# A change to a kernel

A Trainium2 kernel in raw Bass. Each change is traced through the code before it is run; then its result is given, and at the end why.

## The inputs

From the reference program:

~~~python
D_MODEL = 1024
BATCH = 1
SEQ = 256
DEPTH = 1
PLE_DIM = 256
N_DIFF_HEADS = 8
DIFF_HEAD_DIM = 64
DIFF_V_DIM = 2 * DIFF_HEAD_DIM
N_RET_HEADS = 4
RET_KEY_DIM = 128
RET_VAL_DIM = 2 * RET_KEY_DIM
D_FF = 4 * D_MODEL
Q_BLOCK = 128
RET_CHUNK = 128
EPS = 1e-6
DIFF_QK_W = N_DIFF_HEADS * 2 * DIFF_HEAD_DIM
DIFF_V_W = N_DIFF_HEADS * DIFF_V_DIM
RET_QK_W = N_RET_HEADS * RET_KEY_DIM
RET_V_W = N_RET_HEADS * RET_VAL_DIM
IN_SPLITS = (DIFF_QK_W, DIFF_QK_W, DIFF_V_W,
             RET_QK_W, RET_QK_W, RET_V_W, RET_V_W,
             D_MODEL, D_MODEL)
D_IN = sum(IN_SPLITS)
D_MIX = D_MODEL
MLA_HEADS = 8
MLA_NOPE = 64
MLA_ROPE = 32
MLA_V = 64
MLA_Q_RANK = 384
MLA_KV_RANK = 256
ROPE_BASE = 10000.0
MOBA_HEADS = 8
MOBA_HEAD_DIM = 64
MOBA_BLOCK = 256
MOBA_TOPK = 3
D_FF_2 = 2816
FFN_RES = 0.5
NEG_INF = -1e30
IN_SPLITS_2 = (MLA_Q_RANK, MLA_KV_RANK, MLA_ROPE,
             MOBA_HEADS * MOBA_HEAD_DIM, MOBA_HEADS * MOBA_HEAD_DIM, MOBA_HEADS * MOBA_HEAD_DIM)
def setup_inputs(seed=0):
    out = dict(first_inputs(seed))
    for name, value in second_inputs(seed + 1).items():
        if name != "x":
            out[name + "_2"] = value
    return out
def setup_inputs(seed=0):
    import zlib
    import numpy as np
    out = dict(_drawn_inputs(seed))
    spreads = {}
    factors = {'g_mix': 2.747,
     'lam_k1': 4.012,
     'lam_q2': 4.191,
     'g_diff_sub': 6.138,
     'g_ret_sub': 8.0,
     'g_mlp': 3.106,
     'g_ple': 200.0,
     'ffn1_norm_2': 6.52,
     'mix_norm_2': 6.453,
     'mla_q_norm_2': 8.0,
     'mla_kv_norm_2': 8.0,
     'ffn2_norm_2': 7.572,
     'final_norm_2': 20.45}
    for name, (base, spread) in spreads.items():
        noise = np.random.default_rng([zlib.crc32(name.encode()), seed]).standard_normal(out[name].shape)
        drawn = base * np.exp(spread * noise) if base else spread * noise
        out[name] = __import__('jax').numpy.asarray(drawn.astype(out[name].dtype))
    for name, factor in factors.items():
        out[name] = (out[name] * factor).astype(out[name].dtype)
    return out
~~~

## The kernel

This version passes the check below. Parts that the changes do not touch are left out, as marked.

~~~python
import math
from contextlib import ExitStack
import numpy as np
import concourse.bass as bass
from concourse import mybir
P = 128
D, TB, SEQ = 1024, 2, 256
KT = D // P
EPS = 1e-6
BIG = 1e30
RAW_SLOTS, HI_SLOTS = 6, 4
UNIT = 2048
HALF = 512
LINE = 2048
WARM = (7, 4)
CUT = 640
DH, DHD = 8, 64
RH, RK, RV = 4, 128, 256
DFF = 4096
LAM_INIT = 0.8 - 0.6 * math.exp(-0.3 * 0)
# ... lines 21 to 26 stand in the diff
MQ = NOPE + ROPE
UNITS = [("in", 32), ("bd", 4), ("br", 4), ("out", 4), ("ff", 32), ("pl", 1), ("pg", 4),
         ("f1", 33), ("in2", 10), ("uq", 2), ("ukv", 1), ("o2", 4), ("f2", 33)]
U0, _n = {}, 0
for _name, _count in UNITS:
    U0[_name] = _n
    _n += _count
N_UNITS = _n
IN2 = [(0, QR), (QR, KVR + ROPE), (QR + KVR + ROPE, 512), (QR + KVR + ROPE + 512, 512),
       (QR + KVR + ROPE + 1024, 512)]
O2_ROWS = (2, 3, 0, 1)
CB_IN2, CB_UQ, CB_UKV = IN_CB, IN_CB + len(IN2), IN_CB + len(IN2) + 2
ACC = {name: n for n, name in enumerate(["bd", "br", "out", "ff", "pg", "f1", "o2", "f2"])}
NORMS = ["mix", "mlp", "ple", "mid", "ffn1", "mix2", "ffn2", "final"]
NORM_X = {"mlp": "out", "ple": "ff", "mid": "pg", "mix2": "f1", "ffn2": "o2", "final": "f2"}
SQ = {item: n for n, item in enumerate(
    [(name, tb) for name in NORMS[:3] for tb in range(TB)]
    + [(name, tb) for tb in range(TB) for name in ("mid", "ffn1")]
    + [(name, tb) for name in NORMS[5:] for tb in range(TB)])}
def unit_width(u):
# ... lines 47 to 53 left out
def work_batches():
# ... lines 55 to 73 left out
    order += [("f1", i, tb) for i in range(FF2 // SUB) for tb in range(TB)]
# ... lines 75 to 83 left out
    order += [("f2", i, tb) for i in range(FF2 // SUB) for tb in range(TB)]
    return {name: n for n, name in enumerate(order)}
def score_maps():
# ... lines 87 to 93 left out
    return {name: n for n, name in enumerate(order)}
WB, SM = work_batches(), score_maps()
SRC = {name: 4 * n for n, name in enumerate(["ya", "m", "final"])}
GAIN = {"c": 32, "final": 48}
X_SUM = {"mlp": "out", "ple": "ff", "ffn1": "pg", "mix2": "f1", "ffn2": "o2"}
X_HALF = {name: TB * n for n, name in enumerate(X_SUM)}
COLUMN = {"mix": 0, "mlp": 32, "ple": 40, "ffn1": 48, "mid": 56, "mix2": 64, "ffn2": 72, "yr": 80}
BLOCKS = 4
# ... lines 102 to 114 left out
def two_blocks(nc, x_d, p_d, g_mix, w_in, lam_q1, lam_k1, lam_q2, lam_k2, g_diff, g_ret, w_bd, w_br, w_out,
# ... lines 116 to 120 left out
    at = [-(-nc.sbuf_base // 128) * 128]
    named = {}
    def sb(name, shape, dt=f32, where=None):
        size = (2 if dt == bf16 else 4) * int(np.prod(shape[1:]))
        if where is None:
            where = at[0]
            at[0] += -(-size // 32) * 32
        named[name] = where
        return nc.alloc_sbuf_tensor_at(name, shape, dt, offset=where)
    ss = sb("ss", [P, 2 * len(NORMS)])
    rs = sb("rs", [P, 2 * len(NORMS)])
    ms = sb("ms", [P, 2 * len(NORMS)])
    rs2 = sb("rs2", [P, TB])
    nhalf = sb("nhalf", [P, 16])
    lam_s = sb("lam_s", [P, 4])
    neglam = sb("neglam", [P, 1])
    ssy, msy, rsy = (sb(n, [P, TB * DH]) for n in ("ssy", "msy", "rsy"))
    ssr, msr, rsr = (sb(n, [P, TB * RH]) for n in ("ssr", "msr", "rsr"))
    ssc, msc, rsc = (sb(n, [P, 4]) for n in ("ssc", "msc", "rsc"))
    mn = sb("mn", [P, 32, TB])
# ... lines 141 to 147 stand in the diff
    w_hi = [sb(f"w_hi{s}", [P, UNIT], f32r) for s in range(HI_SLOTS)]
    hA = [sb(f"hA_{s}", [P, KT, SEQ], f32r) for s in ("hi", "lo")]
    hB = [sb(f"hB_{s}", [P, KT, SEQ], f32r) for s in ("hi", "lo")]
    x = sb("x", [P, TB, D])
    src = sb("src", [P, TB, D])
    gain = sb("gain", [P, D])
    g_rows = [sb(f"g_rows{n}", [32, P], f32, named["gain"] + 4 * P * n) for n in range(3)]
    gd = sb("gd", [P, P], f32, named["gain"] + 4 * HALF)
    junk = sb("junk", [P, D], bf16)
    masks = sb("masks", [P, P + 2 * 384])
    ident, mask, negdist = masks[:, 0:P], masks[:, P:P + 384], masks[:, P + 384:P + 768]
    vjunk = sb("vjunk", [P, P], bf16)
    rjunk = sb("rjunk", [P, RV], bf16)
    rsm = sb("rsm", [P, 32, TB])
    arena = -(-at[0] // 512) * 512
    def lay(start, *parts):
        out = []
        for name, shape, *dt in parts:
            out.append(sb(name, shape, dt[0] if dt else f32, start))
            start += -(-4 * int(np.prod(shape[1:])) // 32) * 32
        assert start <= nc.sbuf_usable_end, (name, start)
        return out
    qaT, kaT, va, qrT, krT, vr, gr, ga, yr, sT0, sT1 = lay(
        arena, ("qaT", [P, DH, SEQ]), ("kaT", [P, DH, SEQ]), ("va", [P, TB, D]), ("qrT", [P, RH, SEQ]),
        ("krT", [P, RH, SEQ]), ("vr", [P, TB, D]), ("gr", [P, TB, D]), ("ga", [P, TB, D]),
        ("yr", [P, TB, D]), ("sT0", [P, 384]), ("sT1", [P, 384]))
    (gg,) = lay(arena, ("gg", [P, TB, D]))
# ... lines 175 to 180 left out
    fT0, fT1, act_r, act_f, pl_s, sg, pT0, pT1, p_sb, gain_mid = lay(
        arena, ("fT_hi", [P, 4, SEQ], f32r), ("fT_lo", [P, 4, SEQ], f32r), ("act_r", [P, TB, HALF]),
        ("act_f", [P, TB, HALF]), ("pl_s", [P, TB, D]), ("sg", [P, TB, D]),
        ("pT_hi", [P, 2, SEQ], f32r), ("pT_lo", [P, 2, SEQ], f32r), ("p_sb", [P, TB, 256]), ("gain_mid", [P, D]))
    fT, pT = [fT0, fT1], [pT0, pT1]
    (mix_t,) = lay(named["va"], ("mix_t", [P, TB, D]))
    (mq_tm, mk_tm, mv, mqT, mkT, cq, ckv, q_tm, k_tm, v_tm, qT, kT, pos_k, posdist, kr) = lay(
        arena, ("mq_tm", [P, TB, 512]), ("mk_tm", [P, TB, 512]), ("mv", [P, TB, 512]), ("mqT", [P, 4, SEQ]),
        ("mkT", [P, 4, SEQ]), ("cq", [P, TB, QR]), ("ckv", [P, TB, KVR + ROPE]),
        ("q_tm", [P, TB, MH, MQ]), ("k_tm", [P, TB, MH, MQ]), ("v_tm", [P, TB, MH, MV]),
        ("qT", [MQ, MH, SEQ]), ("kT", [MQ, MH, SEQ]), ("pos_k", [P, SEQ]), ("posdist", [P, 384]),
        ("kr", [P, TB, ROPE]))
    (cT0,), (cT1,) = (lay(named[where], (name, [P, 5, SEQ], f32r)) for where, name in (("qT", "cT_hi"), ("kT", "cT_lo")))
    cT = [cT0, cT1]
    (rope_t, rot_t) = lay(named["kr"] + 4 * TB * ROPE, ("rope_t", [P, TB, ROPE]), ("rot_t", [P, TB, MH, ROPE]))
    cos2, sin2, ang, turns_ = lay(named["rot_t"] + 4 * TB * MH * ROPE, ("cos2", [P, TB, ROPE]), ("sin2", [P, TB, ROPE]),
                                  ("ang", [P, TB, 16]), ("turns_", [P, TB, 16]))
    pos_ki, pos_qi, pos_q, freq = lay(named["turns_"] + 4 * TB * 16, ("pos_ki", [P, SEQ], i32), ("pos_qi", [P, TB], i32),
                                      ("pos_q", [P, TB]), ("freq", [P, 16]))
    (xg,) = lay(named["qT"], ("xg", [P, TB, D]))
    ctx = ExitStack()
    bank = [ctx.enter_context(nc.psum_tensor(f"bank{i}", [P, HALF], f32)) for i in range(8)]
    acc = lambda tb, c: bank[2 * tb + c]
    proj = lambda cb, tb: bank[2 * (cb % 2) + tb]
# ... lines 205 to 210 stand in the diff
        return sems[name]
    raw_in = [sem(f"raw_in{s}") for s in range(RAW_SLOTS)]
    first_in = [sem(f"first_in{n}") for n in range(6)]
    zeros_ready = sem("zeros_ready")
    first_hi, first_lo = sem("first_hi"), sem("first_lo")
    nhalf_ready, act_warm = sem("nhalf_ready"), sem("act_warm")
    hi_ready = sem("hi_ready")
    lo_ready = sem("lo_ready")
    unit_used = sem("unit_used")
    x_in = [sem(f"x_in{n}") for n in range(4)]
    p_in, ident_in, mask_in, lam_in, gd_in = (sem(n) for n in ("p_in", "ident_in", "mask_in", "lam_in", "gd_in"))
    gain_in, mid_in = sem("gain_in"), sem("mid_in")
    g_in = [sem(f"g_in{n}") for n in range(3)]
    g_zero, g_turned, g_ready = sem("g_zero"), sem("g_turned"), sem("g_ready")
    half_sum, norm_lo = sem("half_sum"), sem("norm_lo")
    rs2_ready = sem("rs2_ready")
    decay_in, pos_in = [sem("decay_in0"), sem("decay_in1")], sem("pos_in")
    square_sum = sem("square_sum")
    rstd_ready = sem("rstd_ready")
# ... lines 230 to 233 left out
    split_hi = sem("split_hi")
    proj_done, proj_out = sem("proj_done"), sem("proj_out")
    acc_done, acc_out = sem("acc_done"), sem("acc_out")
    up_done, act_ready, up_out = sem("up_done"), sem("act_ready"), sem("up_out")
    score_done, score_out = sem("score_done"), sem("score_out")
    bias_ready = sem("bias_ready")
    exp_ready = sem("exp_ready")
    comb_ready = sem("comb_ready")
    ysq, rsq = sem("ysq"), sem("rsq")
    ystd, rstd_r, cstd = sem("ystd"), sem("rstd_r"), sem("cstd")
    gates_ready = sem("gates_ready")
    yr_src = sem("yr_src")
    lam_prod, lam_exp = sem("lam_prod"), sem("lam_exp")
    pl_done, pl_out, pg_sig = sem("pl_done"), sem("pl_out"), sem("pg_sig")
    csq, c_src = sem("csq"), sem("c_src")
    pos_ready, ang_ready, trig_ready = sem("pos_ready"), sem("ang_ready"), sem("trig_ready")
    rot_ready, kr_ready = sem("rot_ready"), sem("kr_ready")
    heads_done = sem("heads_done")
    heads_out = [sem("heads_out0"), sem("heads_out1")]
# ... lines 253 to 259 stand in the diff
    block = ctx.enter_context(nc.Block())
    @block.sync
    def _(sp):
        def load(u, pieces, turns=0):
            if u >= RAW_SLOTS:
                sp.wait_ge(unit_used, u - RAW_SLOTS + 1 + 12 * turns)
            for dst, w in pieces:
                sp.dma_start(dst, w).then_inc(raw_in[u % RAW_SLOTS], 16)
        def narrow(u, w, kt0, n, c0, cols, turns=0):
            view = unit_view(raw[u % RAW_SLOTS], n, cols)
            h = -(-n // 2)
            load(u, [(view[:, a:b, :], w[(kt0 + a) * P:(kt0 + b) * P, bass.ds(c0, cols)]
                      .rearrange("(t p) n -> p t n", p=P)) for a, b in ((0, h), (h, n))], turns)
        def wide(u, w, row0, turns=0):
            view = unit_view(raw[u % RAW_SLOTS], 2, D)
            load(u, [(view[:, j, :], w[bass.ds(row0 + j * P, P), :]) for j in range(2)], turns)
        def gate_up(u, w_g, w_u, kt0, c0, turns=0):
            view = unit_view(raw[u % RAW_SLOTS], 4, 2 * SUB)
            load(u, [(view[:, :, s * SUB:(s + 1) * SUB], w[kt0 * P:(kt0 + 4) * P, bass.ds(c0, SUB)]
                      .rearrange("(t p) n -> p t n", p=P)) for s, w in enumerate((w_g, w_u))], turns)
# ... lines 280 to 320 left out
        def gated(u, w_g, w_u, w_d):
            for j in range(2):
                gate_up(u + j, w_g, w_u, 4 * j, 0)
            def step(i, r=0, turns=0):
                v = u + 2 + 3 * (i - 1)
                for j in range(2):
                    gate_up(v + j, w_g, w_u, 4 * j, r * (4 * SUB) + i * SUB, turns)
                wide(v + 2, w_d, r * (4 * SUB) + (i - 1) * SUB, turns)
# ... lines 329 to 332 left out
            step(FF2 // SUB - 1)
            wide(u + 32, w_d, FF2 - SUB)
        gated(U0["f1"], w_g1, w_u1, w_d1)
        for n, (c0, cols) in enumerate(IN2):
            for j in range(2):
                narrow(U0["in2"] + 2 * n + j, w_in2, 4 * j, 4, c0, cols)
# ... lines 339 to 341 left out
        for n, j in enumerate(O2_ROWS):
            wide(U0["o2"] + n, w_out2, 2 * j * P)
        gated(U0["f2"], w_g2, w_u2, w_d2)
        sp.wait_ge(scaled, 1)
# ... lines 346 to 349 left out
    def rows_of(name):
# ... lines 351 to 355 left out
        if kind in ("ff", "f1", "f2"):
            tb, k0, n, pair = name[2], 0 if kind == "ff" else 2 * (name[1] % 2), 4 if kind == "ff" else 2, fT
        elif kind == "cq":
            tb, k0, n, pair = name[1], 0, 3, cT
        else:
            tb, k0, n, pair = name[1], 4 * name[2], 4, hB if kind in ("ya", "m", "ple") else hA
        return ([t[:, k0:k0 + n, tb * P:(tb + 1) * P] for t in pair],
                b[:, 0:n * P].rearrange("p (k t) -> p k t", t=P))
    def rotate(engine, link, v, out, t, cos, sin):
        half = ROPE // 2
        link(engine.tensor_tensor(t[..., 0:half], v[..., half:ROPE], sin[..., 0:half], ALU.mult))
        link(engine.tensor_tensor(t[..., half:ROPE], v[..., 0:half], sin[..., half:ROPE], ALU.mult))
        link(engine.tensor_tensor(out, v, cos, ALU.mult))
        return engine.tensor_tensor(out, out, t, ALU.add)
    @block.tensor
    def _(pe):
        def product(outs, h, kt, tb, u, col):
            hi, lo = (t[:, kt, tb * P:(tb + 1) * P] for t in h)
            spans = [(o, slice(col + n * HALF, col + n * HALF + o.shape[-1])) for n, o in enumerate(outs)]
            part = {"hi": w_hi[u % HI_SLOTS], "lo": w_lo[u % RAW_SLOTS]}
            return [(o, x_part, part[p][:, c]) for x_part, p in ((hi, "hi"), (hi, "lo"), (lo, "hi"))
                    for o, c in spans]
        def products(outs, h, kt0, n, tb, u, cols, first, last, du=0, t0=0, operand=None):
            if u > 1:
                pe.wait_ge(lo_ready, u + 1 + du)
            for t in range(t0, n):
# ... lines 382 to 389 left out
                todo = product(outs, h, kt0 + t, tb, u, t * cols)
                for m, (o, a, w) in enumerate(todo):
                    mm = pe.matmul(o, a, w, start=first and t == 0 and m < len(outs),
                                   stop=last and t == n - 1 and m >= len(todo) - len(outs))
            return mm
# ... lines 395 to 397 left out
        def turn(name, blocks, dw=0):
            work_free(WB[name], dw)
            col = 0
            for blk in blocks:
                rows, cols = blk.shape[0], blk.shape[-1]
                mm = pe.transpose(work(name)[0:cols, col:col + rows], blk, ident)
                col += rows
            mm.then_inc(work_done, 1)
# ... lines 406 to 424 left out
        def narrow_block(out, name, u, tb, cols, middle=None):
            for j in range(2):
                mm = products([out], hA, 4 * j, 4, tb, u + j, cols, j == 0, j == 1, operand=name)
                if tb:
                    mm.then_inc(unit_used, 1)
                if middle and j == 0:
                    middle()
            return mm
# ... lines 433 to 472 left out
        def gain_turn(n):
            pe.transpose(bank[4][:, 32 * n:32 * n + 32], g_rows[n][0:32, :], ident[0:32, 0:32]).then_inc(g_turned, 1)
        def warm_up(n):
            for _ in range(n):
                pe.matmul(bank[5][:, :], junk[:, 0:P], junk[:, 0:HALF], start=True, stop=True)
# ... lines 478 to 482 left out
        for cb in range(IN_CB):
# ... lines 484 to 499 left out
            else:
                for j in range(2):
                    for tb in range(TB):
                        mm = products([proj(cb, tb)[:, :]], hA, 4 * j, 4, tb, u + j, HALF, j == 0, j == 1)
                        if j and tb == 0:
                            mm.then_inc(proj_done, 1)
                    mm.then_inc(unit_used, 1)
# ... lines 507 to 537 left out
        def unit(h, u0, j, tb, operand):
            return products([acc(tb, c)[:, :] for c in range(2)], h, 2 * j, 2, tb, u0 + j, D, j == 0, j == 3,
                            operand=operand if operand in COLUMN else None)
        def square_product(name, h, u0, operand, before=None, steps=()):
            steps = dict(steps)
            for tb in range(TB):
                acc_free(name, tb)
                for j in range(4):
# ... lines 546 to 549 left out
                    mm = unit(h, u0, j, tb, operand)
                    if tb:
                        mm.then_inc(unit_used, 1)
                    elif j == 3:
                        mm.then_inc(acc_done, 1)
# ... lines 555 to 577 left out
        def ff_up(u, name, i, steps, cols, du=0, di=0):
            for j in range(2):
                for tb in range(TB):
                    if j == 0 and i > 1:
                        pe.wait_ge(up_out, 2 * steps - 1 + tb + 2 * di)
                    mm = products([up(tb)[:, :]], hA, 4 * j, 4, tb, u + j, HALF, j == 0, j == 1, du)
                    if j and tb == 0:
                        mm.then_inc(up_done, 1)
                mm.then_inc(unit_used, 1)
# ... lines 587 to 592 left out
        def relu_step(i, r=0, start=False):
            v = U0["ff"] + 2 + 4 * (i - 1)
            ff_up(v, "ff", i, i, HALF, 12 * r, 3 * r)
            for j in range(2):
                for tb in range(TB):
# ... lines 598 to 602 left out
                    mm = products([acc(tb, c)[:, :] for c in range(2)], fT, 2 * j, 2, tb, v + 2 + j, D,
                                  start and j == 0, False, 12 * r)
                mm.then_inc(unit_used, 1)
# ... lines 606 to 611 left out
        def ple_product(tb):
# ... lines 613 to 615 left out
            mm = products([bank[4 + c][:, :] for c in range(2)], pT, 0, 2, tb, U0["pl"], D, True, True)
            mm.then_inc(unit_used if tb else pl_done, 1)
        ple_product(0)
        for tb in range(TB):
            turned(("ff", last, tb))
            for j in range(2):
                mm = products([acc(tb, c)[:, :] for c in range(2)], fT, 2 * j, 2, tb, u + 30 + j, D, False, j == 1)
                if tb:
                    mm.then_inc(unit_used, 1)
            if tb == 0:
                mm.then_inc(acc_done, 1)
# ... lines 627 to 631 left out
        def gated(name, norm, base):
            u, n = U0[name], FF2 // SUB
            ff_up0(u, norm)
            def down(v, i, tb, r=0, first=False, last=False):
                turned((name, i, tb), 4 * r)
                return products([acc(tb, c)[:, :] for c in range(2)], fT, 2 * (i % 2), 2, tb, v, D, first, last,
                                12 * r)
            def step(i, r=0):
                v = u + 2 + 3 * (i - 1)
                ff_up(v, name, i, base + i, SUB, 12 * r, 4 * r)
                for tb in range(TB):
# ... lines 643 to 645 left out
                    mm = down(v + 2, i - 1, tb, r, i == 1)
                mm.then_inc(unit_used, 1)
            step(1)
            with pe.Fori(0, 2) as r:
                for i in range(2, 6):
                    step(i, r)
            v, i = u + 2 + 3 * (n - 2), n - 1
            pe.wait_ge(up_out, 2 * (base + i))
            narrow_block(up(0)[:, :], None, v, 0, HALF, lambda: ff_turn(name, i - 1, 2 * (base + i), SUB))\
                .then_inc(up_done, 1)
            narrow_block(up(1)[:, :], None, v, 1, HALF, lambda: ff_turn(name, i, 2 * (base + n), SUB, blocks=(0,)))
            down(v + 2, i - 1, 0)
            ff_turn(name, i, 2 * (base + n), SUB, blocks=(1,))
            down(v + 3, i, 0, last=True).then_inc(acc_done, 1)
            if name == "f1":
                down(v + 2, i - 1, 1).then_inc(unit_used, 1)
                src_turn("mix2", 0)
                down(v + 3, i, 1, last=True).then_inc(unit_used, 1)
            else:
# ... lines 665 to 676 stand in the diff
            if kind == "b":
                half = slice(h % 2 * BD, h % 2 * BD + BD)
                scores(("b", h), mqT[half], mkT[half], h // 2)
            else:
                scores(("l", h), qT, kT, h)
        def pair(kind, j, beside):
            for h in (2 * j, 2 * j + 1):
                m = SOFT[kind, h]
                pe.wait_ge(exp_ready, m + 1)
                turn((kind + "a", h), [L[:, m % 4, b * P:(b + 1) * P] for b in range(3)])
                if 2 * j + 2 < BH:
                    head_scores(kind, h + 2)
            if beside:
                beside()
            name = (kind + "v", j)
            b = work(name)
            work_free(WB[name])
            for h in (2 * j, 2 * j + 1):
                turned((kind + "a", h))
# ... lines 696 to 699 left out
                mm = pe.matmul(b[:, c + BD:c + 2 * BD], a[:, 2 * P:384], v[1], start=False, stop=True)
            mm.then_inc(work_done, 1)
        for n, (_, cols) in enumerate(IN2):
# ... lines 703 to 711 left out
            else:
                for j in range(2):
                    for tb in range(TB):
                        mm = products([proj(cb, tb)[:, 0:cols]], hA, 4 * j, 4, tb, u + j, cols, j == 0, j == 1)
                        if j and tb == 0:
                            mm.then_inc(proj_done, 1)
                    mm.then_inc(unit_used, 1)
# ... lines 719 to 728 left out
        def queries(n):
            cb = CB_UQ + n
            pe.wait_ge(proj_out, 2 * cb - 2)
            for tb in range(TB):
                turned(("cq", tb))
                mm = products([proj(cb, tb)[:, 0:QR]], cT, 0, 3, tb, U0["uq"] + n, QR, True, True)
                mm.then_inc(unit_used if tb else proj_done, 1)
        def keys_values(tb):
            pe.wait_ge(proj_out, 2 * CB_UKV)
            turned(("ckv",))
            mm = products([acc(tb, c)[:, :] for c in range(2)], [t[:, 3:5, :] for t in cT], 0, 2, tb, U0["ukv"], D,
                          True, True)
            mm.then_inc(unit_used if tb else proj_done, 1)
        def turn_heads(buf):
            for j in range(MH // 2):
                for n, (h, tb) in enumerate((h, tb) for h in (2 * j, 2 * j + 1) for tb in range(TB)):
                    mm = pe.transpose(bank[j][0:MQ, n * P:(n + 1) * P], buf[:, tb, h, :], ident)
                mm.then_inc(heads_done, 1)
# ... lines 747 to 755 left out
        def output(n, tb, t0=0, t1=2):
# ... lines 757 to 760 left out
            return products([acc(tb, c)[:, :] for c in range(2)], hA, 2 * O2_ROWS[n], t1, tb, U0["o2"] + n, D,
                            n == 0, n == 3, t0=t0)
        def output_step(n, tb):
            mm = output(n, tb)
            if tb:
                mm.then_inc(unit_used, 1)
# ... lines 767 to 773 left out
        for j, beside in enumerate((lambda: keys_values(0), lambda: keys_values(1), turn_queries, turn_keys)):
# ... lines 775 to 783 left out
        for j, beside in enumerate((lambda: output_step(0, 1), lambda: output_step(1, 0), lambda: output(1, 1, t1=1),
# ... lines 785 to 795 left out
        gated("f2", "ffn2", DFF // HALF + FF2 // SUB)
    @block.scalar
    def _(act):
# ... lines 799 to 808 left out
        def split(name, di=0):
# ... lines 810 to 814 left out
            c0 = COLUMN[name[0]] + BLOCKS * name[2]
            act.wait_ge(g_ready, 1 if name[0] == "mix" else 2)
            for n in range(BLOCKS):
                act.activation(dst[:, n, :], b[:, n, :], ACT.Copy, scale=g_col[:, c0 + n:c0 + n + 1]).then_inc(split_hi, 1)
# ... lines 819 to 821 left out
        def squares(name, tb):
# ... lines 823 to 832 left out
            act.activation(junk[:, :], x[:, tb, :], ACT.Square, accum_out=ss[:, n:n + 1]).then_inc(square_sum, 1)
# ... lines 834 to 842 left out
        def proj_copy(cb):
            dst = [(qk_tm[cb % 2], 0)] * 4 + [(va, 0), (va, HALF)] + [(qk_tm[cb % 2], 0)] * 2
            dst += [(b, c) for b in (vr, gr, ga, gg) for c in (0, HALF)]
            buf, c0 = dst[cb]
            for tb in range(TB):
                proj_ready(cb, tb, U0["in"] + 2 * cb + 1)
                f = ACT.Sigmoid if cb > 12 else ACT.Copy
                act.activation(buf[:, tb, c0:c0 + HALF], proj(cb, tb)[:, :], f, scale=inv_rms("mix", tb))\
                   .then_inc(proj_out, 1)
        def exps(m, ready):
            act.wait_ge(score_out, ready + 1)
            for tb, c in enumerate((slice(0, P), slice(P, 384))):
                e = act.activation(L[:, m % 4, c], L[:, m % 4, c], ACT.Exp, bias=mn[:, m, tb:tb + 1], scale=-1.0,
                                   accum_out=sm[:, m, tb:tb + 1])
# ... lines 857 to 877 left out
        act.activation(vjunk[:, 0:1], nhalf[:, 0:1], ACT.Square).then_inc(act_warm, 1)
# ... lines 879 to 973 left out
        def ple_copy(tb):
# ... lines 975 to 978 left out
            for c in range(2):
                s = act.activation(pl_s[:, tb, c * HALF:(c + 1) * HALF], bank[4 + c][:, :], ACT.Copy)
            s.then_inc(pl_out, 1)
        def ple_gate(tb):
# ... lines 983 to 987 left out
            for c in range(2):
                s = act.activation(sg[:, tb, c * HALF:(c + 1) * HALF], acc(tb, c)[:, :], ACT.Sigmoid, scale=scale)
# ... lines 990 to 1012 left out
        def gated(name, norm, base):
            u, n = U0[name], FF2 // SUB
            def silu(i, tb, r=0):
                step_ready(base + i, tb, u + 1 + (3 * i - 1 if i else 0), 4 * r, 12 * r)
                act.activation(act_r[:, tb, 0:SUB], up(tb, i)[:, 0:SUB], ACT.Silu, scale=inv_rms(norm, tb))\
# ... lines 1018 to 1062 left out
        for n in range(1, 5):
# ... lines 1064 to 1069 left out
            if n == 2:
                act.wait_ge(proj_out, 2 * (CB_IN2 + 2))
                for tb in range(TB):
                    for m, (buf, cols) in enumerate(((cq, QR), (ckv, KVR))):
# ... lines 1074 to 1076 left out
                        act.activation(junk[:, 0:cols], buf[:, tb, 0:cols], ACT.Square, accum_out=ssc[:, k:k + 1])\
# ... lines 1078 to 1092 left out
        def keys_values_copy(tb):
            proj_ready(CB_UKV, tb, U0["ukv"])
            scale = rsc[:, 2 + tb:3 + tb]
            for c in range(2):
                heads = acc(tb, c)[:, :].rearrange("p (h c) -> p h c", c=NOPE + MV)
# ... lines 1098 to 1100 left out
        def heads_copy(first, buf):
            for j in (1, 3):
                act.wait_ge(heads_done, first + j + 1)
                act.activation(buf[:, 2 * j:2 * j + 2, :], bank[j][0:MQ, :].rearrange("p (h t) -> p h t", t=SEQ),
# ... lines 1105 to 1121 left out
        hi(U0["o2"] + 2)
        pair("b", 3, True)
        heads_copy(MH // 2, kT)
        hi(U0["o2"] + 3)
        for tb in range(TB):
            split(("cat", tb, 1))
        for h in range(2):
            exps(SOFT["l", h], SM["l", h])
        for j in range(MH // 2):
            pair("l", j, j == MH // 2 - 1)
            if j == 1:
                hi(U0["f2"])
        for tb in range(TB):
            split(("cat", tb, 0))
        hi(U0["f2"] + 1)
        squares("ffn2", 0)
        split_rows("ffn2", 0)
        hi(U0["f2"] + 2)
        squares("ffn2", 1)
        split_rows("ffn2", 1)
# ... lines 1142 to 1158 stand in the diff
    @block.vector
    def _(vec):
        chain = [0]
        def link(ins):
            chain[0] += 1
            ins.then_inc(vec_step, 1)
            vec.wait_ge(vec_step, chain[0])
        def lo(u, du=0):
            if u >= N_UNITS:
                return
            vec.wait_ge(hi_ready, u + 1 + du)
            w = unit_width(u)
            vec.tensor_tensor(w_lo[u % RAW_SLOTS][:, 0:w], raw[u % RAW_SLOTS][:, 0:w],
                              w_hi[u % HI_SLOTS][:, 0:w].bitcast(f32), ALU.subtract).then_inc(lo_ready, 1)
        def split(name, di=0):
            if name[0] in COLUMN:
                low_blocks(name, range(BLOCKS))
                return
            (hi, dst), b = rows_of(name)
            vec.wait_ge(split_hi, SPLIT[name] + 1 + 2 * di)
            vec.tensor_tensor(dst, b, hi.bitcast(f32), ALU.subtract).then_inc(work_out[WB[name] % 2], 1)
        def low_blocks(name, blocks):
            (hi, dst), b = rows_of(name)
            c0 = COLUMN[name[0]] + BLOCKS * name[2]
            vec.wait_ge(split_hi, SPLIT[name] + BLOCKS)
            for n in blocks:
                vec.scalar_tensor_tensor(out=dst[:, n, :], in0=b[:, n, :], scalar=g_col[:, c0 + n:c0 + n + 1],
                                         in1=hi[:, n, :].bitcast(f32), op0=ALU.mult, op1=ALU.subtract)\
# ... lines 1187 to 1195 left out
        def x_add(name, tb, scale):
            sums_ready(name, tb)
            for c in range(2):
                xs = x[:, tb, c * HALF:(c + 1) * HALF]
                vec.scalar_tensor_tensor(out=xs, in0=acc(tb, c)[:, :], scalar=scale, in1=xs,
                                         op0=ALU.mult, op1=ALU.add).then_inc(acc_out if c else half_sum, 1)
        def logits(name, b, scale):
            m = SOFT[name]
            vec.wait_ge(score_done, SM[name] + 1)
            for tb, c in enumerate((slice(0, P), slice(P, 384))):
                t = vec.tensor_tensor_reduce(out=L[:, m % 4, c], in0=score(name)[:, c], in1=b[:, c], scale=-scale,
                                             scalar=3e38, op0=ALU.add, op1=ALU.min, accum_out=mn[:, m, tb:tb + 1])
# ... lines 1208 to 1212 left out
        def combine(h):
# ... lines 1214 to 1216 left out
            link(vec.scalar_tensor_tensor(out=qc[:, h, :], in0=rsm[:, m + 1, :], scalar=neglam[:, 0:1],
                                          in1=sm[:, m, :], op0=ALU.mult, op1=ALU.mult))
            for tb, c in enumerate((slice(0, P), slice(P, 384))):
                t = vec.scalar_tensor_tensor(out=L[:, (m + 1) % 4, c], in0=L[:, (m + 1) % 4, c],
                                             scalar=qc[:, h, tb:tb + 1], in1=L[:, m % 4, c],
                                             op0=ALU.mult, op1=ALU.add)
            t.then_inc(comb_ready, 1)
        def head_squares(name, h, buf, width, heads, sums, counter, scratch):
            n = WB[name, h]
            vec.wait_ge(work_out[n % 2], n // 2 + 1)
            for tb in range(TB):
# ... lines 1228 to 1231 left out
                vec.tensor_tensor_reduce(out=scratch[:, 0:width], in0=y, in1=y, scale=1.0, scalar=0.0, op0=ALU.mult,
                                         op1=ALU.add, accum_out=sums[:, tb * heads + h:tb * heads + h + 1])\
# ... lines 1234 to 1244 left out
        vec.memset(junk[:, 0:HALF], 0.0).then_inc(zeros_ready, 1)
        vec.wait_ge(g_turned, 1)
        vec.tensor_copy(g_col[:, 0:32], bank[4][:, 0:32]).then_inc(g_ready, 1)
# ... lines 1248 to 1260 left out
        for k in range(IN_CB):
            step = k - 1
            if k == 3:
                vec.wait_ge(g_turned, 3)
                link(vec.tensor_copy(g_col[:, 32:96], bank[4][:, 32:96]))
                g1, g2 = (g_col[:, COLUMN[name]:COLUMN[name] + KT] for name in ("ffn1", "mid"))
                vec.tensor_tensor(g1, g1, g2, ALU.mult).then_inc(g_ready, 1)
                vec.wait_ge(lam_in, 64)
                for n in range(2):
                    vec.tensor_tensor_reduce(out=lam_w[:, n, :], in0=lam_v[:, 2 * n, :], in1=lam_v[:, 2 * n + 1, :],
                                             scale=1.0, scalar=0.0, op0=ALU.mult, op1=ALU.add,
                                             accum_out=lam_s[:, n:n + 1]).then_inc(lam_prod, 1)
            if step in (1, 2, 3, 4, 7, 8):
                cb = step - 1
                dst, b0 = {0: (qaT, 0), 1: (qaT, 4), 2: (kaT, 0), 3: (kaT, 4), 6: (qrT, 0), 7: (krT, 0)}[cb]
                for tb in range(TB):
                    n = WB["qk", cb, tb]
                    vec.wait_ge(work_done, n + 1)
                    vec.tensor_copy(dst[:, b0:b0 + 4, tb * P:(tb + 1) * P],
                                    bank[6 + n % 2][:, :].rearrange("p (b t) -> p b t", t=P))\
# ... lines 1281 to 1283 left out
            if 11 <= step < 15:
# ... lines 1285 to 1287 left out
                vec.tensor_tensor(sT[h % 2][:, :], score(("r", h))[:, 0:384], decay[h % 2][:, :], ALU.mult)\
# ... lines 1289 to 1294 left out
            if step == 5:
                vec.wait_ge(lam_exp, 1)
                link(vec.tensor_tensor(lam_s[:, 0:1], lam_s[:, 3:4], lam_s[:, 2:3], ALU.subtract))
                link(vec.tensor_scalar(neglam[:, :], lam_s[:, 0:1], -LAM_INIT, None, ALU.add))
            if 5 <= step < 13:
                combine(step - 5)
            if k == 15:
                vec.wait_ge(ystd, 1)
                vec.wait_ge(gd_in, 16)
                for n in range(2 * TB):
                    y = src[:, n // 2, n % 2 * HALF:(n % 2 + 1) * HALF].rearrange("p (h c) -> p h c", c=P)
                    r = rsy[:, n * DH // 2:(n + 1) * DH // 2]
                    link(vec.tensor_tensor(y, y, r.unsqueeze(2).to_broadcast([P, DH // 2, P]), ALU.mult))
                    vec.scalar_tensor_tensor(out=y, in0=y, scalar=1.0 - LAM_INIT,
                                             in1=gd[:, :].unsqueeze(1).to_broadcast([P, DH // 2, P]),
                                             op0=ALU.mult, op1=ALU.mult).then_inc(src_ready, 1)
# ... lines 1311 to 1319 left out
        for tb in range(TB):
            y = yr[:, tb, :].rearrange("p (h c) -> p h c", c=RV)
            r = rsr[:, tb * RH:(tb + 1) * RH]
            link(vec.tensor_tensor(y, y, r.unsqueeze(2).to_broadcast([P, RH, RV]), ALU.mult))
            vec.tensor_tensor(yr[:, tb, :], yr[:, tb, :], gr[:, tb, :], ALU.mult).then_inc(yr_src, 1)
        def gate(name, tb, g, dst):
            sums_ready(name, tb)
            for c in range(2):
                cols = slice(c * HALF, (c + 1) * HALF)
                t = vec.tensor_tensor(dst[:, tb, cols], acc(tb, c)[:, :], g[:, tb, cols], ALU.mult)
            t.then_inc(acc_out, 1)
        vec.wait_ge(proj_out, 2 * IN_CB)
        def mix(tb):
            gate("br", tb, gg, mix_t)
            vec.wait_ge(acc_out, 2 * ACC["br"] + tb + 1)
            for c in range(2):
                cols = slice(c * HALF, (c + 1) * HALF)
                vec.tensor_tensor(src[:, tb, cols], src[:, tb, cols], mix_t[:, tb, cols], ALU.add)\
# ... lines 1338 to 1363 left out
        def square(i, tb, r=0):
            vec.wait_ge(act_ready, 2 * i + tb + 1 + 6 * r)
            vec.scalar_tensor_tensor(out=act_f[:, tb, :], in0=up(tb, i)[:, :], scalar=0.0, in1=act_r[:, tb, :],
                                     op0=ALU.max, op1=ALU.mult).then_inc(up_out, 1)
# ... lines 1368 to 1395 left out
        def mid(tb):
            vec.wait_ge(pg_sig, tb + 1)
            for c in range(2):
                cols = slice(c * HALF, (c + 1) * HALF)
                link(vec.tensor_tensor(sg[:, tb, cols], sg[:, tb, cols], pl_s[:, tb, cols], ALU.mult))
                vec.tensor_tensor(x[:, tb, cols], x[:, tb, cols], sg[:, tb, cols], ALU.add)\
                   .then_inc(acc_out if c else half_sum, 1)
        def mid_norm(tb):
# ... lines 1404 to 1407 left out
            vec.scalar_tensor_tensor(out=x[:, tb, :], in0=x[:, tb, :], scalar=rs[:, n:n + 1], in1=gain_mid[:, :],
                                     op0=ALU.mult, op1=ALU.mult).then_inc(mid_ready, 1)
# ... lines 1410 to 1419 left out
        def gated(name, norm_in, base, norm_out):
            u, n = U0[name], FF2 // SUB
            def multiply(i, tb, r=0):
                n = SQ[norm_in, tb]
                vec.wait_ge(act_ready, 2 * (base + i) + tb + 1 + 8 * r)
                vec.scalar_tensor_tensor(out=act_f[:, tb, 0:SUB], in0=up(tb, i)[:, SUB:2 * SUB], scalar=rs[:, n:n + 1],
                                         in1=act_r[:, tb, 0:SUB], op0=ALU.mult, op1=ALU.mult).then_inc(up_out, 1)
# ... lines 1427 to 1452 left out
            if norm_out == "final":
                final_norm()
            else:
                x_add(name, 0, 0.5)
                split_rows(norm_out, 0)
                x_add(name, 1, 0.5)
                split_rows(norm_out, 1)
                lo(v + 6)
        def final_norm():
            def add(tb, c):
                xs = x[:, tb, c * HALF:(c + 1) * HALF]
                return vec.scalar_tensor_tensor(out=xs, in0=acc(tb, c)[:, :], scalar=0.5, in1=xs, op0=ALU.mult, op1=ALU.add)
            def by_gain(tb, c):
                cols = slice(c * HALF, (c + 1) * HALF)
                vec.tensor_tensor(xg[:, tb, cols], x[:, tb, cols], gain[:, cols], ALU.mult).then_inc(x_gain, 1)
            sums_ready("f2", 0)
            add(0, 0)
            add(0, 1).then_inc(acc_out, 1)
            vec.wait_ge(gain_in, GAIN["final"])
# ... lines 1472 to 1490 stand in the diff
        def positions():
            vec.wait_ge(pos_in, 64)
            link(vec.tensor_copy(pos_k[:, :], pos_ki[:, :]))
            link(vec.tensor_copy(pos_q[:, :], pos_qi[:, :]))
            vec.tensor_scalar(posdist[:, 0:P], pos_k[:, 0:P], pos_q[:, 0:1], None, ALU.subtract)
            link(vec.tensor_scalar(posdist[:, P:384], pos_k[:, :], pos_q[:, 1:2], None, ALU.subtract))
            link(vec.scalar_tensor_tensor(out=posdist[:, :], in0=posdist[:, :], scalar=-1.0, in1=posdist[:, :],
                                          op0=ALU.mult, op1=ALU.min))
            vec.tensor_tensor(posdist[:, :], posdist[:, :], mask, ALU.add).then_inc(pos_ready, 1)
            for tb in range(TB):
                link(vec.tensor_scalar(ang[:, tb, :], freq[:, :], pos_q[:, tb:tb + 1], None, ALU.mult))
            link(vec.tensor_scalar(turns_[:, :, :], ang[:, :, :], 1 / (2 * math.pi), None, ALU.mult))
            link(vec.tensor_scalar(turns_[:, :, :], turns_[:, :, :], 1.5 * 2 ** 23, None, ALU.add))
            link(vec.tensor_scalar(turns_[:, :, :], turns_[:, :, :], -1.5 * 2 ** 23, None, ALU.add))
            part1 = 6.28125
            part2 = float(np.float32(round((2 * math.pi - part1) * 2 ** 21) / 2 ** 21))
            for part in (part1, part2, 2 * math.pi - part1 - part2):
                link(vec.scalar_tensor_tensor(out=ang[:, :, :], in0=turns_[:, :, :], scalar=-part, in1=ang[:, :, :],
                                              op0=ALU.mult, op1=ALU.add))
            edge = float(np.nextafter(np.float32(math.pi), np.float32(0)))
            link(vec.tensor_scalar(sin2[:, :, 16:32], ang[:, :, :], edge, -edge, ALU.min, ALU.max))
            link(vec.scalar_tensor_tensor(out=cos2[:, :, 0:16], in0=sin2[:, :, 16:32], scalar=-1.0,
                                          in1=sin2[:, :, 16:32], op0=ALU.mult, op1=ALU.min))
            vec.tensor_scalar(cos2[:, :, 0:16], cos2[:, :, 0:16], math.pi / 2, None, ALU.add).then_inc(ang_ready, 1)
        def trig_pairs():
            vec.wait_ge(trig_ready, 2)
            link(vec.tensor_copy(cos2[:, :, 16:32], cos2[:, :, 0:16]))
            link(vec.tensor_scalar(sin2[:, :, 0:16], sin2[:, :, 16:32], -1.0, None, ALU.mult))
# ... lines 1519 to 1527 left out
        def pair_y(kind, j):
# ... lines 1529 to 1532 left out
            c0 = (2 * j + (MH if kind == "b" else 0)) * BD
            vec.tensor_tensor(src[:, :, c0:c0 + 2 * BD].rearrange("p t (h c) -> p h t c", c=BD),
                              work((kind + "v", j))[:, 0:4 * BD].rearrange("p (h t c) -> p h t c", h=2, t=TB),
                              rsm[:, m:m + 2, :].unsqueeze(3).to_broadcast([P, 2, TB, BD]), ALU.mult)\
# ... lines 1537 to 1543 left out
        def heads_copy(first, buf):
            for j in (0, 2):
                vec.wait_ge(heads_done, first + j + 1)
                vec.tensor_copy(buf[:, 2 * j:2 * j + 2, :], bank[j][0:MQ, :].rearrange("p (h t) -> p h t", t=SEQ))\
# ... lines 1548 to 1561 left out
        for tb in range(TB):
            for n, (buf, c0, cols) in enumerate(((cq, 0, QR), (ckv, QR, KVR))):
                vec.tensor_tensor(buf[:, tb, 0:cols], buf[:, tb, 0:cols], gain[:, c0:c0 + cols], ALU.mult)\
# ... lines 1565 to 1612 left out
        gated("f2", "ffn2", DFF // HALF + FF2 // SUB, "final")
    @block.gpsimd
    def _(pool):
# ... lines 1616 to 1620 left out
        def load_gain(name, *parts):
            c0 = 0
            for g in parts:
                n = g.shape[-1]
                pool.dma_start(gain[:, c0:c0 + n], g.partition_broadcast(P)).then_inc(gain_in, 16)
                c0 += n
        def inverse_rms(s, m, r, width):
            link(pool.tensor_scalar(m, s, 1.0 / width, EPS, ALU.mult, ALU.add))
            return pool.tensor_tensor(r, m, nhalf[:, 0:r.shape[-1]], ALU.pow)
        def rstd(name):
            for tb in range(TB):
                n = SQ[name, tb]
                pool.wait_ge(square_sum, n + 1)
                inverse_rms(ss[:, n:n + 1], ms[:, n:n + 1], rs[:, n:n + 1], D).then_inc(rstd_ready, 1)
        def head_bias(k, base, slope, scale):
            pool.tensor_scalar(bias[k % 2][:, :], base, slope / scale, 1.0, ALU.mult, ALU.mult).then_inc(bias_ready, 1)
        pool.memset(nhalf[:, :], -0.5).then_inc(nhalf_ready, 1)
        pool.wait_ge(nhalf_ready, 1)
        def gain_rows(n, *rows):
            for k, g in enumerate(rows):
# ... lines 1641 to 1646 left out
        for n, lam in enumerate((lam_q1, lam_k1, lam_q2, lam_k2)):
# ... lines 1648 to 1669 left out
        pool.tensor_tensor(rs2[:, :], rs[:, n:n + 2], rs[:, n:n + 2], ALU.mult).then_inc(rs2_ready, 1)
# ... lines 1671 to 1678 left out
        for tb in range(TB):
            m, n = SQ["mid", tb], SQ["ffn1", tb]
            pool.wait_ge(square_sum, m + 1)
            inverse_rms(ss[:, m:m + 1], ms[:, m:m + 1], rs[:, m:m + 1], D).then_inc(rstd_ready, 1)
            pool.wait_ge(rstd_ready, m + 1)
            pool.wait_ge(square_sum, n + 1)
            link(inverse_rms(ss[:, n:n + 1], ms[:, n:n + 1], rs[:, n:n + 1], D))
            pool.tensor_tensor(rs[:, n:n + 1], rs[:, n:n + 1], rs[:, m:m + 1], ALU.mult).then_inc(rstd_ready, 1)
# ... lines 1687 to 1696 left out
        for n, cols in enumerate((QR, KVR)):
# ... lines 1698 to 1713 left out
        inverse_rms(ss[:, n:n + 1], ms[:, n:n + 1], rs[:, n:n + 1], D).then_inc(rstd_ready, 1)
        pool.wait_ge(mean_ready, 1)
        pool.tensor_tensor(rs[:, n + 1:n + 2], ms[:, n + 1:n + 2], nhalf[:, 0:1], ALU.pow).then_inc(rstd_ready, 1)
# ... lines 1717 to 1737 left out
def kernel(**inputs):
# ... lines 1739 to 1750 left out
    out = nc.dram_tensor("out", (SEQ, D), mybir.dt.float32, kind="ExternalOutput").ap()
# ... lines 1752 to 1754 left out
    return r.results[0]["out"].reshape(1, SEQ, D)
~~~

## The check

Each version is built for the chip and then run in the instruction-level simulator with its race detector on. The run must end, and the outputs must be finite and agree with the reference within bounds. A version can fail by a data race, a semaphore race, a deadlock, NaN or inf, wrong values, a read of memory that it has not written, or a refusal by the build. The simulator fills memory that was never written with NaN and refuses most reads of bytes that still belong to an earlier tile.

## Change 1, to the kernel above

~~~diff
--- before.py
+++ after.py
@@ -21,6 +21,7 @@
 IN_CB = 16
 FF2 = 2816
 SUB = 256
+LAST = ((0, HALF), (HALF, HALF + SUB), (HALF + SUB, D))
 MH, NOPE, ROPE, MV = 8, 64, 32, 64
 QR, KVR = 384, 256
 BH, BD = 8, 64
@@ -141,7 +142,7 @@
     sm = sb("sm", [P, 32, TB])
     qc = sb("qc", [P, DH, TB])
     g_col = sb("g_col", [P, 96])
-    ss2 = sb("ss2", [P, 4])
+    ss2 = sb("ss2", [P, 8])
     at[0] = -(-at[0] // LINE) * LINE
     raw = [sb(f"raw{s}", [P, UNIT]) for s in range(RAW_SLOTS)]
     w_lo = [sb(f"w_lo{s}", [P, UNIT], f32r, named[f"raw{s}"]) for s in range(RAW_SLOTS)]
@@ -205,6 +206,7 @@
     up = lambda tb, i=1: bank[4 + tb if i else tb]
     score = lambda name: bank[4 + SM[name] % 2]
     work = lambda name: bank[6 + WB[name] % 2]
+    last_sum = lambda c0: bank[6] if c0 > HALF else acc(1, c0 // HALF)
     sems = {}
     def sem(name):
         sems[name] = ctx.enter_context(nc.semaphore(name))
@@ -253,7 +255,7 @@
     k_full = sem("k_full")
     vec_step, pool_step = sem("vec_step"), sem("pool_step")
     last_half, half_added, half_squared = sem("last_half"), sem("half_added"), sem("half_squared")
-    x_gain, mean_ready, scaled = sem("x_gain"), sem("mean_ready"), sem("scaled")
+    x_gain, mean_part, mean_ready, scaled = (sem(n) for n in ("x_gain", "mean_part", "mean_ready", "scaled"))
     out_done = sem("out_done")
     def unit_view(buf, n, cols):
         return buf[:, 0:n * cols].rearrange("p (t n) -> p t n", n=cols)
@@ -665,12 +667,14 @@
                 turned((name, i - 1, 1))
                 turned((name, i, 1))
                 pe.wait_ge(lo_ready, v + 4)
-                for c in range(2):
+                for c0, c1 in LAST:
+                    out = last_sum(c0)[:, 0:c1 - c0]
                     for w, k0 in ((v + 2, 2 * ((i - 1) % 2)), (v + 3, 2 * (i % 2))):
                         for t in range(2):
-                            todo = product([acc(1, c)[:, :]], fT, k0 + t, 1, w, t * D + c * HALF)
+                            todo = product([out], fT, k0 + t, 1, w, t * D + c0)
                             for m, (o, a, b) in enumerate(todo):
-                                mm = pe.matmul(o, a, b, start=False, stop=(w, t, m) == (v + 3, 1, 2))
+                                mm = pe.matmul(o, a, b, start=c0 > HALF and (w, t, m) == (v + 2, 0, 0),
+                                               stop=(w, t, m) == (v + 3, 1, 2))
                     mm.then_inc(last_half, 1)
         gated("f1", "ffn1", DFF // HALF)
         def head_scores(kind, h):
@@ -1142,17 +1146,18 @@
         hi(U0["f2"] + 3)
         gated("f2", "ffn2", DFF // HALF + FF2 // SUB)
         squares("final", 0)
-        def half_square(c):
-            act.wait_ge(half_added, c + 1)
+        def last_square(n):
+            c0, c1 = LAST[n]
+            act.wait_ge(half_added, n + 1)
             act.wait_ge(square_sum, SQ["final", 0] + 1)
-            act.activation(junk[:, c * HALF:(c + 1) * HALF], x[:, 1, c * HALF:(c + 1) * HALF], ACT.Square,
-                           accum_out=ss2[:, c:c + 1]).then_inc(half_squared, 1)
-        half_square(0)
+            act.activation(junk[:, c0:c1], x[:, 1, c0:c1], ACT.Square, accum_out=ss2[:, n:n + 1]).then_inc(half_squared, 1)
+        last_square(0)
         act.wait_ge(x_gain, 2)
         act.activation(src[:, 0, :], xg[:, 0, :], ACT.Copy, scale=inv_rms("final", 0)).then_inc(scaled, 1)
-        act.wait_ge(half_squared, 1)
-        half_square(1)
-        act.wait_ge(x_gain, 4)
+        for n in (1, 2):
+            act.wait_ge(half_squared, n)
+            last_square(n)
+        act.wait_ge(x_gain, 2 + len(LAST))
         act.activation(src[:, 1, CUT:D], xg[:, 1, CUT:D], ACT.Copy, scale=inv_rms("final", 1)).then_inc(scaled, 1)
         act.wait_ge(scaled, 2)
         act.dma_start(out_d[P:2 * P, CUT:D], src[:, 1, CUT:D]).then_inc(out_done, 16)
@@ -1472,19 +1477,27 @@
             vec.wait_ge(acc_out, 2 * ACC["f2"] + 1)
             for c in range(2):
                 by_gain(0, c)
-            for c in range(2):
-                vec.wait_ge(last_half, c + 1)
-                add(1, c).then_inc(half_added, 1)
-                if c:
-                    vec.wait_ge(half_squared, 1)
-                    vec.tensor_scalar(ss2[:, 2:3], ss2[:, 0:1], 1.0 / D, EPS, ALU.mult, ALU.add)
-                vec.wait_ge(half_added, c + 1)
-                by_gain(1, c)
+            for n, (c0, c1) in enumerate(LAST):
+                vec.wait_ge(last_half, n + 1)
+                xs, end = x[:, 1, c0:c1], D if n == 1 else c1
+                vec.scalar_tensor_tensor(out=x[:, 1, c0:end], in0=last_sum(c0)[:, 0:end - c0], scalar=0.5,
+                                         in1=x[:, 1, c0:end], op0=ALU.mult, op1=ALU.add).then_inc(half_added, 1)
+                if n:
+                    vec.wait_ge(half_squared, n)
+                    if n == 2:
+                        vec.wait_ge(mean_part, 1)
+                    part = vec.tensor_scalar(ss2[:, 4:5], ss2[:, 0:1], 1.0 / D, EPS, ALU.mult, ALU.add) if n == 1 else \
+                        vec.scalar_tensor_tensor(out=ss2[:, 5:6], in0=ss2[:, 1:2], scalar=1.0 / D, in1=ss2[:, 4:5],
+                                                 op0=ALU.mult, op1=ALU.add)
+                    part.then_inc(mean_part, 1)
+                vec.wait_ge(half_added, n + 1)
+                vec.tensor_tensor(xg[:, 1, c0:c1], xs, gain[:, c0:c1], ALU.mult).then_inc(x_gain, 1)
             n = SQ["final", 1]
-            vec.wait_ge(x_gain, 4)
-            vec.wait_ge(half_squared, 2)
-            vec.scalar_tensor_tensor(out=ms[:, n:n + 1], in0=ss2[:, 1:2], scalar=1.0 / D, in1=ss2[:, 2:3],
+            vec.wait_ge(half_squared, len(LAST))
+            vec.wait_ge(mean_part, 2)
+            vec.scalar_tensor_tensor(out=ms[:, n:n + 1], in0=ss2[:, 2:3], scalar=1.0 / D, in1=ss2[:, 5:6],
                                      op0=ALU.mult, op1=ALU.add).then_inc(mean_ready, 1)
+            vec.wait_ge(x_gain, 2 + len(LAST))
             vec.wait_ge(rstd_ready, n + 1)
             vec.tensor_scalar(src[:, 1, 0:CUT], xg[:, 1, 0:CUT], rs[:, n:n + 1], None, ALU.mult).then_inc(src_ready, 1)
         gated("f1", "ffn1", DFF // HALF, "mix2")
~~~

### Trace

1. Hunks in order.
- `LAST` is added: (0,512), (512,768), (768,1024).
- `ss2` goes from 4 to 8 fp32 columns.
- `last_sum(c0)` is added: bank 2 for 0, bank 3 for 512, bank 6 for 768.
- Semaphore `mean_part` is added.
- PE tail of `gated("f2")`: three column groups in place of two, the third in bank 6 with a start flag; `last_half` reaches 3.
- ACT: `last_square(n)` over `LAST`, `half_squared` reaches 3, final wait `x_gain` 5.
- Vector: loop over `LAST`, partial means in ss2 columns 4 and 5, `mean_part` reaches 2, final wait moved.

2. Space and names. `sb` rounds sizes to 32 bytes; 4 columns took 16 bytes rounded to 32, and 8 columns take exactly 32. No address after `ss2` moves. One more semaphore stays below the 256 on the core, of which some are reserved. `last_sum` is defined beside `acc` and used in later closures. `by_gain` and `add` remain defined for tb 0.

3. PE operand ranges. `out = last_sum(c0)[:, 0:c1 - c0]` is 512, 256 and 256 wide. `product` takes columns `col` to `col + o.shape[-1]`, with col = t*1024 + c0. For t=1, c0=768 that is 1792:2048, the exact end of a 2048-wide unit. For c0=512, t=0 it is 512:768. Each output stays in one bank. The weight columns match the output columns.

4. What does each bank hold? Before the tail, tb 1's earlier downs ran with `acc(1, c)` 512 wide, so bank 3 has, in columns 256:512, the sums of units 0 to 8 for columns 768:1024. The tail adds units 9 and 10 (v+2 and v+3) to bank 2 in full, to bank 3 columns 0:256 only, and to bank 6 columns 0:256 for 768:1024. Is the older partial in bank 3 lost? Vector at n=1 has `end = D`, so it adds 0.5*bank3[:, 0:512] to x[512:1024]; at n=2 it adds 0.5*bank6[:, 0:256] to x[768:1024]. The sum is old part plus last two units, each exactly once, scaled 0.5 each. The values agree up to rounding.

5. Flags in bank 6. `start=c0 > HALF and (w, t, m) == (v + 2, 0, 0)` is true for the first of 12 matmuls only. Per the Trainium skill's page on PSUM, that clears the bank's written bits over its quadrants and overwrites; the other 11 lack the flag and add. All cover the same 256 columns. Nothing of the old transposes enters the result. In banks 2 and 3 start is False on every tail matmul, so their bits stay set and they accumulate.

6. Is bank 6 free when the PE starts on it? It is a `work` bank. The last four work entries are ("f2",9,0), ("f2",9,1), ("f2",10,0), ("f2",10,1), and the two of one i have opposite parities. The last user of bank 6 is thus one of the i=10 entries. If it is tb 0's, `down(v + 3, i, 0, last=True)` runs `turned((name, 10, 0))`; if tb 1's, `turned((name, i, 1))` comes just above the loop. The body of `turned` is left out, but its result feeds fT, which vector's `split` writes with `work_out` after `vec.wait_ge(split_hi, ...)`. That wait covers ACT's read of the same bank, and `work_out` covers vector's. Both parities close, and no later transpose exists to reuse the bank.

7. Bank conflicts. At n=0 vector reads bank 2 after `last_half` 1 while PE writes bank 3. At n=1 it reads bank 3 after `last_half` 2, while PE writes bank 6. At n=2 it reads bank 6 after `last_half` 3, PE being done. MATMULs complete in program order, so the increment on the last matmul of each group also covers the earlier writes to bank 3 columns 256:512. No two engines meet in one bank.

8. Does reading bank 3 columns 256:512 matter, whose last matmul carried stop False? The Trainium skill's PSUM page says `last_mm` has no observable effect and that a synchronised read of a partial sum mid-group is allowed. A simulator objection to an open group cannot be excluded from the printed lines; it leaves some doubt.

9. Vector on x. n=1 writes x[512:1024], `half_added` 2, then waits for `half_added` 2 before its gain product on x[512:768]. n=2 reads x[768:1024] as `in1`; the same wait has already ordered the n=1 write. It writes x[768:1024], `half_added` 3, waits 3, then multiplies. xg gets 0:512, 512:768, 768:1024, all of tb 1. Meanwhile `last_square(1)` on ACT reads x[512:768] only, disjoint from the n=2 write. `last_square(2)` waits for `half_added` 3. Each semaphore here has one incrementing engine, and vector waits on its own value before each next increment of `half_added`.

10. Mean chain. n=1: `half_squared` 1, ss2[4] = ss2[0]/D + EPS, `mean_part` 1. n=2: `half_squared` 2 and `mean_part` 1, ss2[5] = ss2[1]/D + ss2[4], `mean_part` 2. End: `half_squared` 3 and `mean_part` 2, ms = ss2[2]/D + ss2[5]. EPS enters once. Each read of ss2 follows a wait on its writer. Pool's power waits `mean_ready` 1, still one increment.

11. Can the waits cycle? Vector n=1 waits for square 0, needing `half_added` 1 (given) and the tb 0 square, independent of tb 1. Vector n=2 waits for `half_squared` 2: ACT must first pass `x_gain` 2 (given by tb 0), finish scaling tb 0 with pool's rstd, then needs `half_added` 2 (given). Square 2 needs `half_added` 3, which vector issues before waiting on anything of ACT in that trip. The final `half_squared` 3 follows. `mean_ready` precedes the wait on `rstd_ready`. No cycle appears.

12. `x_gain` counts 2 + 3 = 5, and both final waits use 2 + len(LAST) = 5. ACT and vector read tb 1's xg only after that. CUT = 640 falls inside the second piece, but the full count covers it. Whether an omitted pool or sync line waits on `x_gain` is not shown; an old wait of 4 would still not hang.

13. junk and ss2 writes on ACT: squares write disjoint ranges of junk; the whole-width tb 0 square is ordered by the `square_sum` wait. Vector operands are legal: one PSUM tensor input per instruction.

14. No fault was found. The riskiest new access is PE's start into bank 6, closed by the two `turned` waits; second is the read of bank 3 columns 256:512, ordered by `last_half` 2. The forecast is a pass.

Verdict before the run: it passes the check (chance of passing: 87 in 100).

### Result

The version passed the check. It also gave the right result on a Trainium2 chip.

## Why change 1 passed

A near version failed with a data race:

~~~text
PsumBankConflict: PSUM bank conflict (core 0): DVE READ(bank3) and the earlier PE WRITE(bank3) both use PSUM bank 3, partitions 0-31, and nothing orders them: the earlier instruction is PE instruction #4600 and engine DVE is only synchronized with PE instructions through #4588.
Prior Instruction I-5656 :  PE Matmult out=[dt.float32@bank3_set+256:[[512, 128], [1, 256]]] in=[dt.float32r@w_hi3_85_set+1792:[[2048, 128], [1, 256]], dt.float32r@fT_lo_126_set+384:[[1024, 128], [1, 128]]] start_tensor_calc=False stop_tensor_calc=True tile_size=(128, 128) tile_position=(0, 0)  update:S[last_half]++1
[cut]
~~~

From that version to this one:

~~~diff
--- before.py
+++ after.py
@@ -207,4 +207,5 @@
     score = lambda name: bank[4 + SM[name] % 2]
     work = lambda name: bank[6 + WB[name] % 2]
+    last_sum = lambda c0: bank[6] if c0 > HALF else acc(1, c0 // HALF)
     sems = {}
     def sem(name):
@@ -668,11 +669,11 @@
                 pe.wait_ge(lo_ready, v + 4)
                 for c0, c1 in LAST:
-                    out = acc(1, c0 // HALF)[:, c0 % HALF:c0 % HALF + c1 - c0]
+                    out = last_sum(c0)[:, 0:c1 - c0]
                     for w, k0 in ((v + 2, 2 * ((i - 1) % 2)), (v + 3, 2 * (i % 2))):
                         for t in range(2):
                             todo = product([out], fT, k0 + t, 1, w, t * D + c0)
                             for m, (o, a, b) in enumerate(todo):
-                                mm = pe.matmul(o, a, b, start=False, stop=(w, t, m) == (v + 3, 1, 2),
-                                               skip_group_check=c0 > HALF)
+                                mm = pe.matmul(o, a, b, start=c0 > HALF and (w, t, m) == (v + 2, 0, 0),
+                                               stop=(w, t, m) == (v + 3, 1, 2))
                     mm.then_inc(last_half, 1)
         gated("f1", "ffn1", DFF // HALF)
@@ -1479,9 +1480,11 @@
             for n, (c0, c1) in enumerate(LAST):
                 vec.wait_ge(last_half, n + 1)
-                xs = x[:, 1, c0:c1]
-                vec.scalar_tensor_tensor(out=xs, in0=acc(1, c0 // HALF)[:, c0 % HALF:c0 % HALF + c1 - c0], scalar=0.5,
-                                         in1=xs, op0=ALU.mult, op1=ALU.add).then_inc(half_added, 1)
+                xs, end = x[:, 1, c0:c1], D if n == 1 else c1
+                vec.scalar_tensor_tensor(out=x[:, 1, c0:end], in0=last_sum(c0)[:, 0:end - c0], scalar=0.5,
+                                         in1=x[:, 1, c0:end], op0=ALU.mult, op1=ALU.add).then_inc(half_added, 1)
                 if n:
                     vec.wait_ge(half_squared, n)
+                    if n == 2:
+                        vec.wait_ge(mean_part, 1)
                     part = vec.tensor_scalar(ss2[:, 4:5], ss2[:, 0:1], 1.0 / D, EPS, ALU.mult, ALU.add) if n == 1 else \
                         vec.scalar_tensor_tensor(out=ss2[:, 5:6], in0=ss2[:, 1:2], scalar=1.0 / D, in1=ss2[:, 4:5],
~~~

The place most likely to break is bank 3, which in the near version held two of the three column groups of the tail. The near version put the third group at `acc(1, c0 // HALF)[:, c0 % HALF:...]`, which for c0 = 768 is bank 3, columns 256 to 511. Vector's read at n = 1 needs only `last_half` 2, so PE was free to write the same bank for group three. The message names this pair: a DVE read of bank3 against PE #4600, `bank3_set+256`, with DVE synchronized only through #4588. The gap of 12 is one group: 2 units, 2 values of `t`, 3 products. Disjoint columns did not help, because the checker and the Trainium skill's PSUM page both count by bank and quadrant.

Here `last_sum` sends group three to `bank[6]`. Its single start matmul overwrites what the transposes left, and `turned((name, i, 1))` together with the `turned` inside `down(v + 3, i, 0, last=True)` releases the bank. The older sum for columns 768 to 1023 stays in bank 3. `end = D` at n = 1 adds it to x, and n = 2 adds bank 6, so each part enters once. The body of `turned` is left out; that it covers the bank's readers is likely and agrees with the clean run.

The trace in hindsight. The forecast was right. Step 7 decided it: after `last_half` 2 Vector reads bank 3 while PE writes bank 6. Step 4 settled the values, since units 0 to 8 remain in bank 3 and units 9 and 10 go to bank 6. Recounted: 12 matmuls per group, weight columns 1792:2048, `x_gain` 2 + 3 = 5, and 32 bytes for `ss2` before and after. Step 6 rested on the omitted body of `turned`, and step 12 left open other waits on `x_gain`. Step 8's doubt about reading bank 3, columns 256:512, is settled: the simulator accepted it and the chip gave the right result.

To carry over. When an accumulation tail is cut into more column groups so that another engine can read early, check that no group still being written shares a PSUM bank and quadrant with one being read. If a group moves to another bank, check that its old partial sum is still added once and that the new bank's last readers are waited for.
